# A change to a kernel

A Trainium2 kernel in raw Bass. Each change is traced through the code before it is run; then its result is given, and at the end why.

## The inputs

From the reference program:

~~~python
D_MODEL = 1024
BATCH = 1
SEQ = 512
DEPTH = 2
HEAD_DIM = 64
A_HEADS = 8
B_HEADS = 4
DILATED_CONFIGS = ((128, 1), (512, 4), (2048, 16))
MAX_WINDOW = 2048
Q_BLOCK = 128
A_WIDTH = A_HEADS * HEAD_DIM
B_QK_WIDTH = B_HEADS * 2 * HEAD_DIM
B_V_WIDTH = B_HEADS * 2 * HEAD_DIM
ATTN_IN = 3 * A_WIDTH + 2 * B_QK_WIDTH + B_V_WIDTH
ATTN_OUT = A_WIDTH + B_V_WIDTH
ATTN_SPLITS = (A_WIDTH, 2 * A_WIDTH, 3 * A_WIDTH, 3 * A_WIDTH + B_QK_WIDTH, 3 * A_WIDTH + 2 * B_QK_WIDTH)
LRU_WIDTH = D_MODEL
LRU_BLOCKS = 8
LRU_BLOCK_WIDTH = LRU_WIDTH // LRU_BLOCKS
LRU_C = 8.0
REC_CONV = 4
FFN_DIM = 3 * D_MODEL
FFN_CONV = 3
N_EVEN = (DEPTH + 1) // 2
N_ODD = DEPTH // 2
NORM_EPS = 1e-6
NEG_INF = -1e30
CHUNK = 64
A_HEADS_2 = 4
A_W = A_HEADS_2 * HEAD_DIM
A_LEFT_CHUNKS = 8
A_MAX_REL = 128
B_Q_LORA = 256
B_KV_LORA = 128
B_NOPE = 64
B_ROPE = 32
B_V = 64
ROPE_THETA = 10000.0
C_HEADS = 4
C_W = C_HEADS * HEAD_DIM
FORGET_BIAS_MEAN = 3.0
CONV_CH = 256
CONV_K = 31
N_BRANCH = 4
def setup_inputs(seed=0):
    out = dict(first_inputs(seed))
    for name, value in second_inputs(seed + 1).items():
        if name != "x":
            out[name + "_2"] = value
    return out
def setup_inputs(seed=0):
    import zlib
    import numpy as np
    out = dict(_drawn_inputs(seed))
    spreads = {}
    factors = {'a_q_norm': 8.0,
     'a_k_norm': 8.0,
     'b_q_norm': 3.624,
     'b_k_norm': 3.981,
     'b_sub_norm': 3.399,
     'b_lam_q1': 8.0,
     'rec_norm': 4.439,
     'rec_gate_a_b': 8.0,
     'rec_gate_x_b': 8.0,
     'ffn_conv_b': 4.51,
     'b_gate_2': 8.0,
     'rel_bias_2': 5.346,
     'g_q_lat_2': 8.0,
     'g_kv_lat_2': 8.0,
     'b_dw_2': 4.952,
     'g_conv_ln_2': 9.099,
     'b_conv_ln_2': 26.928,
     'b_forget_2': 34.472,
     'g_ffn_2': 2.755}
    for name, (base, spread) in spreads.items():
        noise = np.random.default_rng([zlib.crc32(name.encode()), seed]).standard_normal(out[name].shape)
        drawn = base * np.exp(spread * noise) if base else spread * noise
        out[name] = __import__('jax').numpy.asarray(drawn.astype(out[name].dtype))
    for name, factor in factors.items():
        out[name] = (out[name] * factor).astype(out[name].dtype)
    return out
~~~

## The kernel

This version passes the check below. Parts that the changes do not touch are left out, as marked.

~~~python
import math
from contextlib import ExitStack
import numpy as np
import concourse.bass as bass
from concourse import mybir
F32 = mybir.dt.float32
F32R = mybir.dt.float32r
I32 = mybir.dt.int32
ALU = mybir.AluOpType
ACT = mybir.ActivationFunctionType
P = 128
S = 512
NB = 4
SLAB = 1024
NSLAB = 470
NRAW = 3
NPAIR = 3
NTMP = 9
# ... lines 19 to 21 left out
class Engine:
    def __init__(self, sem):
        self.sem, self.n, self.log, self.seen = sem, 0, [], {}
    def wait(self, toks):
        for t in toks:
# ... lines 27 to 32 left out
            elif self.seen.get(t[0].name, 0) < t[1]:
                self.seen[t[0].name] = t[1]
                self.log.append(["wait", t[0], t[1]])
    def do(self, fn, *after, inc=True):
        self.wait(after)
        self.log.append(["op", fn, inc])
        self.n += bool(inc)
        return (self.sem, self.n)
    def mark(self):
        last = self.log[-1]
# ... lines 43 to 46 left out
    def dma(self, fn, sem, count, *after):
        self.wait(after)
        self.log.append(["dma", fn, sem])
        return (sem, count)
    def play(self, eng):
        for kind, a, b in self.log:
            if kind == "wait":
                eng.wait_ge(a, b)
            elif kind == "dma":
                a(eng).then_inc(b, 16)
# ... lines 57 to 60 left out
class Ring:
    def __init__(self, slots):
        self.slots, self.free, self.i = slots, [None] * len(slots), -1
    def take(self):
        self.i = (self.i + 1) % len(self.slots)
        return self.i, self.slots[self.i], self.free[self.i]
    def give(self, i, tok):
        self.free[i] = tok
# ... lines 69 to 86 left out
    blocks = np.zeros((P, P), np.float32)
# ... lines 88 to 110 left out
def program(nc, x_in, small_in, fixed_in, heads_in, rel_in, pos_in, out):
    lay, nsmall = small_layout()
    ctx = ExitStack()
    with ctx:
        def sb(name, shape, dt=F32):
            return ctx.enter_context(nc.sbuf_tensor(name, shape, dt))
        def sem(name):
            return ctx.enter_context(nc.semaphore(name))
# ... lines 119 to 123 left out
        small = sb("small", [P, nsmall])
# ... lines 125 to 133 left out
        rt = sb("rt", [P, S])
        with nc.sbuf_tensor("att", [P, 32, S], F32) as att:
            pass
        hid = sb("hid", [P, 32, S], F32R)
        banks = [ctx.enter_context(nc.psum_tensor(f"ps{i}", [P, S], F32)) for i in range(8)]
        T, V, A, G, Y = (Engine(sem(n)) for n in ("s_pe", "s_dve", "s_act", "s_pool", "s_sp"))
        s_slab = [sem(f"s_slab{i}") for i in range(NRAW)]
        s_in = [sem(f"s_in{i}") for i in range(5)]
# ... lines 142 to 146 left out
        blocks = common[:, 128:256]
# ... lines 148 to 150 left out
        one1024, one256, one128, one1 = (ones[:, i, :] for i in range(4))
        def col(name, i=0, p0=0, p1=P):
            at = lay[name][0] + i
            return small[p0:p1, at:at + 1]
        free = [None] * 8
        pieces = []
        st = {"slab": -1, "at": SLAB, "ready": 0}
# ... lines 158 to 164 left out
        def prepare(n):
            landed = (s_slab[n % NRAW], 16 * (n // NRAW + 1))
            old = slab_done[n - NPAIR] if n >= NPAIR else None
            src, hi, lo = raw[:, n % NRAW, :], w_hi[:, n % NPAIR, :], w_lo[:, n % NPAIR, :]
            t = A.do(lambda e: e.activation(hi, src, ACT.Copy), landed, old)
            t = G.do(lambda e: e.tensor_tensor(lo, src, hi.bitcast(F32), ALU.subtract), t)
            raw_done.append(t)
            w_tok.append(t)
            if n + NRAW < NSLAB:
                fetch(n + NRAW)
# ... lines 175 to 187 left out
        def split(src, pair, *after, eng=None):
            hi, lo = pair
            t = A.do(lambda e: e.activation(hi, src, ACT.Copy), *after)
            return (eng or V).do(lambda e: e.tensor_tensor(lo, src, hi.bitcast(F32), ALU.subtract), t)
        def parts(buf, k):
            return buf[:, 2 * k, :], buf[:, 2 * k + 1, :]
        def linear(bank, specs, rhs, toks):
            for k, spec in enumerate(specs):
                wh, wl, ready = weight(spec)
                rh, rl = rhs[k]
                for n, (w, x) in enumerate(((wh, rh), (wh, rl), (wl, rh))):
                    first, last = k == n == 0, k == len(specs) - 1 and n == 2
                    t = T.do(lambda e, w=w, x=x, first=first, last=last: e.matmul(
                        banks[bank][:], w, x, start=first, stop=last),
                        ready, toks[k], free[bank] if first else None, inc=last)
            return t
        def stat(bank, lhs, rhs, toks):
            for k, r in enumerate(rhs):
                t = T.do(lambda e, r=r, k=k: e.matmul(banks[bank][:], lhs, r, start=(k == 0),
# ... lines 207 to 215 stand in the diff
        V.do(lambda e: e.memset(ones[:, 1, :], 1.0 / 256))
        V.do(lambda e: e.memset(ones[:, 2, :], 1.0 / 128))
        V.do(lambda e: e.memset(ones[:, 3, :], 1.0))
        V.do(lambda e: e.memset(tiny[:, 0:1], EPS))
        t_ones = (V.sem, V.n)
        eps = tiny[:, 0:1]
        rtok = tiny[:, 10:14]
        bt_n = [0] * 4
        tr = Ring([tmp[:, i, :] for i in range(NTMP)])
        held = set()
        def take():
            while True:
                got = tr.take()
                if got[0] not in held:
                    return got
        def rstd(bank, t_ms, dst=None, more=None):
            i, b, f = take()
            t = A.do(lambda e: e.activation(b, banks[bank][:], ACT.Sqrt, bias=eps, scale=1.0), t_ms, f, t_ones)
            free[bank] = t
            t = V.do(lambda e: e.reciprocal(b if dst is None else dst, b), t, more)
            if dst is not None:
                tr.give(i, t)
            return i, b, t
        norm = {}
        def prepare_chunk(c, gname, g0, t_h, eng=None):
# ... lines 241 to 253 left out
            if eng is V:
                t2 = V.do(lambda e: e.tensor_tensor(b, hT[:, c, :], hT[:, c, :], ALU.mult), t_h, f)
            else:
                t2 = A.do(lambda e: e.activation(b, hT[:, c, :], ACT.Square), t_h, f)
# ... lines 258 to 260 left out
            if c:
                t2 = V.do(lambda e: e.tensor_tensor(acc, acc, b, ALU.add), t2, norm["t"])
# ... lines 263 to 265 left out
        def root():
            if norm["r"] is None:
                t = stat(7, one1024, [norm["acc"]], [[norm["t"], t_ones]])
                tr.give(norm["i"], t)
                held.discard(norm["i"])
                norm["r"] = rstd(7, t, dst=rt[:], more=norm.get("by_token"))[2]
            return norm["r"]
        def scaled(bank, t):
            return V.do(lambda e: e.tensor_tensor(banks[bank][:], banks[bank][:], rt[:], ALU.mult), t, root())
        def root_by_token():
            r = root()
            for b in range(NB):
                t = T.do(lambda e, b=b: e.matmul(banks[7][:, b:b + 1], rt[0:1, P * b:P * b + P], ones[0:1, 3, 0:1],
                                                 start=True, stop=True), r, t_ones, free[7] if b == 0 else None)
# ... lines 280 to 299 stand in the diff
            return free[bank]
        def copy_out(eng, dst, src, bank, t, scale=None, more=None):
            if eng is A:
                t = A.do(lambda e: e.activation(dst, src, ACT.Copy, scale=1.0 if scale is None else scale), t, more)
            elif scale is None:
                t = V.do(lambda e: e.tensor_copy(dst, src), t, more)
            else:
                t = V.do(lambda e: e.tensor_scalar(dst, src, scale, None, ALU.mult), t, more)
            free[bank] = t
            return t
        def residual(bank, c, t, h_tok):
            t = V.do(lambda e: e.tensor_tensor(hT[:, c, :], banks[bank][:], hT[:, c, :], ALU.add), t, h_tok[c])
            free[bank] = t
            h_tok[c] = t
# ... lines 314 to 320 left out
        def values(specs, rhs, width, dst_of, toks, bank0=0):
            for k, spec in enumerate(specs):
                wh, wl, ready = weight(spec, width)
                rh, rl = rhs[k]
                for b in range(NB):
                    for n, (x, w) in enumerate(((rh, wh), (rl, wh), (rh, wl))):
                        first, last = k == n == 0, k == len(specs) - 1 and n == 2
# ... lines 328 to 331 left out
            def copies(t_r):
                out_ = [copy_out(A if b % 2 else V, dst_of(b), banks[bank0 + b][:, 0:width], bank0 + b,
                                 (T.sem, base + b), scale=rtok[:, b:b + 1], more=t_r) for b in range(NB)]
# ... lines 335 to 343 left out
        def scores(i, lanes, tables, t_tables):
            w = P * (i + 1)
            toks = [None, None]
            for n in range(len(lanes[0][0])):
                for k, (mats, t_in) in enumerate(lanes):
                    q, kk = mats[n]
                    first, last = n == 0, n == len(mats) - 1
# ... lines 351 to 354 left out
            for k in range(2):
                s, pb, f = pr.take()
                mn, dn, rd = tcol(), tcol(), tcol()
                t = V.do(lambda e, pb=pb, mn=mn, k=k: e.tensor_tensor_reduce(
                    out=pb[:, 0:w], in0=banks[k][:, 0:w], in1=tables[k][:, 384 - P * i:512], scale=1.0, scalar=3.0e38,
                    op0=ALU.add, op1=ALU.min, accum_out=mn), toks[k], f, t_tables[k])
                free[k] = t
                t2 = A.do(lambda e, pb=pb, mn=mn, dn=dn: e.activation(
                    pb[:, 0:w], pb[:, 0:w], ACT.Exp, bias=mn, scale=-1.0, accum_out=dn), t)
                out_.append((s, pb, dn, rd, t2, t))
            return out_
        pt_free = [None, None]
        LAG = 3
        def attention(units, fill=(), span=None, vfill=()):
# ... lines 369 to 374 stand in the diff
            def ahead(n):
                u, i = blocks[n]
                unit = units[u]
                if i == 0:
                    if u == 0 and "load" in unit:
                        unit["load"]()
                    if "prep" in unit:
                        unit["prep"]()
                    if u + 1 < len(units) and "load" in units[u + 1]:
                        units[u + 1]["load"]()
                live[n] = scores(i, unit["lanes"], unit["tables"], unit["t_tables"])
                if i == NB - 1 and "release" in unit:
                    unit["release"]([x[5] for x in live[n]])
            def weigh(n):
                u, i = blocks[n]
                w = P * (i + 1)
                unit = units[u]
# ... lines 392 to 405 left out
            def turn(n):
                u, i = blocks[n]
                unit = units[u]
                turned = []
                for k, (s, pb, t) in enumerate(live.pop(n)):
                    bk = 2 + ((k + n) % 2 if "lam" in unit else k)
# ... lines 412 to 419 left out
                for k, bk, tt in turned:
                    dst = pt[:, k, 0:i + 1, P * i:P * i + P]
                    src = banks[bk][:, 0:P * (i + 1)].rearrange("p (j c) -> p j c", c=P)
                    more = pt_free[k] if i == 0 else None
                    if k == 0:
                        t = A.do(lambda e, dst=dst, src=src: e.activation(dst, src, ACT.Copy), tt, more)
                    else:
                        t = V.do(lambda e, dst=dst, src=src: e.tensor_copy(dst, src), tt, more)
                    free[bk] = t
                    unit.setdefault("pt", [[], []])[k].append(t)
                if i == NB - 1:
                    late.append(lambda: finish(unit))
            def finish(unit):
                n = 1 if "lam" in unit else 2
                dv = P // n
                for j in range(NB):
                    for k in range(n):
                        v = unit["values"](j, k)
                        t = T.do(lambda e, v=v, j=j, k=k: e.matmul(
# ... lines 439 to 448 stand in the diff
                    ahead(n)
                if 0 <= n - 1 < len(blocks):
                    weigh(n - 1)
                while vfill and nv - len(vfill) < (n + 1) * nv / len(blocks):
# ... lines 453 to 458 stand in the diff
            for src in sources:
                i = sum(bt_n) % len(bslots)
                bt_n[i] += 1
                dst = bslots[i]
                t = Y.dma(lambda e, dst=dst, src=src: e.dma_start(dst, src), s_bt[i], 16 * bt_n[i], bt_free[i])
                out_.append((i, dst, t))
            return out_
# ... lines 466 to 471 stand in the diff
        def mat(name, layer, c0, kn=8, segs=None, lead=()):
            return [(name, (layer,) + lead, P * k, segs or [(c0, c0 + P)]) for k in range(kn)]
        gq = tiny[:, 2:3]
        gqb = tiny[:, 3:4]
        t_gq = V.do(lambda e: e.tensor_scalar(gq, col("a_q_norm"), -0.125, None, ALU.mult), t_small)
        t_gq = V.do(lambda e: e.tensor_scalar(gqb, col("b_q_norm"), -0.125, None, ALU.mult), t_gq)
        lp, le, lam = tiny[:, 4:6], tiny[:, 6:8], tiny[:, 8:9]
        l0 = lay["lam"][0]
        V.do(lambda e: e.tensor_tensor(lp[:, 0:1], small[:, l0:l0 + 1], small[:, l0 + 1:l0 + 2], ALU.mult), t_small)
        t = V.do(lambda e: e.tensor_tensor(lp[:, 1:2], small[:, l0 + 2:l0 + 3], small[:, l0 + 3:l0 + 4], ALU.mult))
        t = T.do(lambda e: e.matmul(banks[6][:, 0:2], one1, lp, start=True, stop=True), t, t_ones)
        t = A.do(lambda e: e.activation(le, banks[6][:, 0:2], ACT.Exp), t)
        free[6] = t
        t = V.do(lambda e: e.tensor_tensor(lam, le[:, 1:2], le[:, 0:1], ALU.subtract), t)
        t_lam = V.do(lambda e: e.tensor_scalar(lam, lam, 0.2, None, ALU.subtract), t)
        va_copies = values(mat("attn_w_in", 0, 0, segs=[(1024, 1536)]), xr_, 512, lambda b: att[:, 16 + b, :], x_tok)
        t = root_by_token()
        va = va_copies(t)
# ... lines 490 to 506 stand in the diff
        y_tok = [None] * 8
        units = []
        extra = [take() for _ in range(2)]
        for e_ in extra:
            held.add(e_[0])
        bslots.extend([btab[:, 0, :], btab[:, 1, :], extra[0][1], extra[1][1]])
        bt_free[2], bt_free[3] = extra[0][2], extra[1][2]
        def tables_of(unit, sources):
            def load():
                unit["loaded"] = load_tables(sources)
            def prep():
                unit["tables"] = [x[1] for x in unit["loaded"]]
                unit["t_tables"] = [x[2] for x in unit["loaded"]]
            def release(toks):
                for (i, _, _), t in zip(unit["loaded"], toks):
                    bt_free[i] = t
            unit.update(load=load, prep=prep, release=release)
        def lane(q, k, p0, p1, toks):
            return [(att[p0:p1, q, :], att[p0:p1, k, :])], toks
# ... lines 526 to 531 stand in the diff
                     values=lambda j, k, c=c: att[:, 16 + j, 128 * c + 64 * k:128 * c + 64 * k + 64], t_v=va,
                     done=branch_done(y, y_tok, c))
            tables_of(u, [heads_in[2 * c], heads_in[2 * c + 1]])
# ... lines 535 to 541 stand in the diff
                     done=done)
            def load(u=u, h=h):
                u["loaded"] = load_tables([heads_in[8 + h]])
            def prep(u=u):
                u["tables"], u["t_tables"] = [u["loaded"][0][1]] * 2, [u["loaded"][0][2]] * 2
            def release(toks, u=u):
# ... lines 548 to 554 stand in the diff
        del bslots[2:]
        project_residual(lambda c: mat("attn_w_out", 0, P * c), y, y_tok, h_tok, "ffn_norm", 0)
        def conv_ffn(layer, gname, g0):
            x_tok = norm["x"]
            wc = lay["ffn_conv_w"][0] + 144 * layer
            bc = lay["ffn_conv_b"][0] + 48 * layer
            for part in range(2):
                toks = []
                for c in range(12 * part, 12 * part + 12):
                    res = []
                    for half in range(2):
                        ch = c + 24 * half
                        bank = (2 * c + half) % 6
                        t = scaled(bank, linear(bank, mat("ffn_w_up", layer, P * ch), xr_, x_tok))
# ... lines 569 to 571 left out
                        bias = small[:, bc + ch:bc + ch + 1]
                        t = A.do(lambda e, b=b, ps=ps, w=w, bias=bias: e.activation(b, ps[:], ACT.Identity, bias=bias,
                                                                                    scale=w[2]), t, f, t_small)
# ... lines 575 to 581 left out
                    tg = A.do(lambda e, bg=bg: e.activation(bg, bg, ACT.Gelu_apprx_tanh), tg)
# ... lines 583 to 601 left out
                                                         op0=ALU.add, op1=ALU.mult), t)
        x_tok = norm["x"]
        sp8, s1, s2, s3 = (sb(f"sp{i}", [P, 8])[:] for i in range(4))
        ap0 = lay["rec_a_param"][0]
        apar = small[:, ap0:ap0 + 8]
        t = V.do(lambda e: e.tensor_scalar(s1, apar, -1.0, None, ALU.mult), t_small)
        t = V.do(lambda e: e.tensor_tensor(s2, apar, s1, ALU.max), t)
        t = A.do(lambda e: e.activation(s2, s2, ACT.Exp, scale=-1.0), t)
        t = log1p_exp_neg(sp8, s2, (s3, sb("sp4", [P, 8])[:]), t)
        t = V.do(lambda e: e.scalar_tensor_tensor(out=sp8, in0=s1, scalar=0.0, in1=sp8, op0=ALU.max, op1=ALU.add), t)
        t_sp = V.do(lambda e: e.tensor_scalar(sp8, sp8, 2.0, None, ALU.mult), t)
        y_tok = [None] * 8
        y = [(hid[:, c, :], hid[:, 8 + c, :]) for c in range(8)]
        hb = sb("hb", [P, 16])
# ... lines 616 to 622 stand in the diff
            bg, bx = 2 * (c % 2), 2 * (c % 2) + 1
            tg = scaled(bg, linear(bg, mat("rec_w_in", 0, P * c), xr_, x_tok))
            t = scaled(bx, linear(bx, mat("rec_w_in", 0, 1024 + P * c), xr_, x_tok))
            m["tg"] = A.do(lambda e: e.activation(g, banks[bg][:], ACT.Gelu_apprx_tanh), tg)
            free[bg] = m["tg"]
            ps = banks[bx]
            w = [col("rec_conv_w", 4 * c + k) for k in range(4)]
            t = A.do(lambda e: e.activation(xc, ps[:], ACT.Identity, bias=col("rec_conv_b", c), scale=w[3]), t, t_small)
            for n in (1, 2, 3):
                t = V.do(lambda e, n=n: e.scalar_tensor_tensor(
                    out=xc[:, n:S], in0=ps[:, 0:S - n], scalar=w[3 - n], in1=xc[:, n:S], op0=ALU.mult, op1=ALU.add), t)
            free[bx] = t
            m["tx"] = t
            m["t"] = split(xc, parts(hid, 8 + c % 2), t)
        def rec_1(c):
            xc, m = att[:, 8 + c, :], rec[c]
            pair = parts(hid, 8 + c % 2)
            ta = linear(4, [("rec_gate_a_w", (0, c), 0, [(0, P)])], [pair], [m["t"]])
            ti = linear(5, [("rec_gate_x_w", (0, c), 0, [(0, P)])], [pair], [m["t"]])
            ir, r, f = gr.take()
            ta = A.do(lambda e: e.activation(r, banks[4][:], ACT.Tanh, bias=hb[:, c:c + 1], scale=0.5), ta, f, t_hb)
            free[4] = ta
# ... lines 645 to 675 stand in the diff
            for stage, lag in ((rec_0, 0), (rec_1, 1), (rec_2, 2), (rec_3, 3)):
                if 0 <= c - lag < 8:
                    stage(c - lag)
        project_residual(lambda c: mat("rec_w_out", 0, P * c), y, y_tok, h_tok, "ffn_norm", 8)
        conv_ffn(1, "g_mix", 0)
        r64 = slice(64, 128)
        i0, ang, f0 = take()
        i1, kk, f1 = take()
        t = V.do(lambda e: e.tensor_copy(kk[r64], rp[r64, :].bitcast(I32)), t_pos, f1)
        t = V.do(lambda e: e.tensor_scalar(ang[r64], kk[r64], ropec[r64, 0:1], None, ALU.mult), t, f0, t_common)
        t = V.do(lambda e: e.tensor_scalar(kk[r64], ang[r64], 1.0 / (2 * math.pi), ropec[r64, 1:2], ALU.mult, ALU.add), t)
        t = V.do(lambda e: e.tensor_scalar(kk[r64], kk[r64], 12582912.0, None, ALU.add), t)
        t = V.do(lambda e: e.tensor_scalar(kk[r64], kk[r64], -12582912.0, None, ALU.add), t)
        c1 = 6.28125
# ... lines 690 to 700 left out
        def rotate(bank, dst, t, scale, t_dst):
            i, a, f = take()
            j, b, g = take()
            t1 = V.do(lambda e: e.tensor_tensor(a[64:96], banks[bank][96:128, :], rp[96:128, :], ALU.mult), t, f, t_rope)
            t2 = V.do(lambda e: e.tensor_tensor(b[64:96], banks[bank][64:96, :], rp[64:96, :], ALU.mult), t, g)
# ... lines 706 to 716 left out
        uu = att[:, 22:24, :]
        dcon = att[:, 28:30, :]
        y2 = [(hid[:, 0, :], hid[:, 2, :]), (hid[:, 1, :], hid[:, 3, :]), parts(hid, 12), parts(hid, 13),
              (hid[:, 4, :], hid[:, 6, :]), (hid[:, 5, :], hid[:, 7, :]), parts(hid, 15), parts(hid, 14)]
        def second(layer):
            x_tok = norm["x"]
            copies = values(mat("w_in_2", layer, 0, segs=[(512, 768), (1696, 1952)]), xr_, 512, lambda b: att[:, 16 + b, :], x_tok)
            def copy_head(n, c0):
                bk = fill_bank.take()[1]
                t = linear(bk, mat("w_in_2", layer, c0), xr_, x_tok)
                tq[n] = free[bk] = V.do(lambda e: e.scalar_tensor_tensor(
                    out=att[:, n, :], in0=banks[bk][:], scalar=-0.125 if n % 4 < 2 else 1.0, in1=rt[:],
                    op0=ALU.mult, op1=ALU.mult), t, root())
            tq, tl, lt, qb, kb, tb, vb, tu, ta = {}, {}, [None] * 3, [None] * 4, [None] * 4, [None] * 4, [None] * 4, {}, []
# ... lines 731 to 737 stand in the diff
                    t = linear(bk, mat("w_in_2", layer, c0), xr_, x_tok)
                    b, q = att[:, 8 + n, :], att[:, 11 + n, :]
                    t = V.do(lambda e, b=b, bk=bk: e.tensor_tensor(b, banks[bk][:], rt[:], ALU.mult), t, root())
                    free[bk] = t
                    sq.append((b, t, q, A.do(lambda e, b=b, q=q: e.activation(q, b, ACT.Square), t)))
            def latent_norms():
# ... lines 744 to 751 stand in the diff
                    t = V.do(lambda e, r=r, g=g, b=b: e.scalar_tensor_tensor(
# ... lines 753 to 758 stand in the diff
                t = linear(bk, mat("w_in_2", layer, 0, segs=[(1952, 1956), 60, (1152, 1184), (1168, 1184), (1152, 1168)]),
                           xr_, x_tok)
                t = scaled(bk, t)
                i, b, f = take()
                held.add(i)
                fg["x"] = (i, b[0:4], V.do(lambda e: e.tensor_scalar(b[0:4], banks[bk][0:4, :],
                                                                     col("b_forget", layer, 0, 4), None, ALU.add), t, f))
                t_krot = rotate(bk, att[64:96, 12, :], t, None, [x[3] for x in sq] + [lt[2]])
                tb[0] = t_krot
                for h in range(1, 4):
                    tb[h] = A.do(lambda e, h=h: e.activation(att[64:96, 12 + h, :], att[64:96, 12, :], ACT.Copy), t_krot)
            def forget_steps():
                got = [take() for _ in range(5)]
                held.update(g[0] for g in got)
# ... lines 773 to 778 left out
                def step(eng, fn_, *after):
                    def go():
                        at["t"] = eng.do(fn_, at["t"], *after)
# ... lines 782 to 813 left out
            def b_query(h):
                bk = fill_bank.take()[1]
# ... lines 816 to 819 left out
                t2 = rotate(bk, att[64:96, 8 + h, :], t, sc, None)
                free[bk] = [t1, t2]
                qb[h] = [t1, t2]
            def b_key(h):
                bk = fill_bank.take()[1]
# ... lines 825 to 827 left out
            def b_values():
                wh, wl, ready = weight(("w_ukv_2", (layer,), 0, [(128 * h + 64, 128 * h + 128) for h in range(4)]), 256)
                rh, rl = lat[2]
                for half in range(2):
                    bk = fill_bank.take()[1]
# ... lines 833 to 840 left out
            def d_input(c):
                b1, b2 = fill_bank.take()[1], fill_bank.take()[1]
                t1 = linear(b1, mat("w_in_2", layer, 1956 + P * c), xr_, x_tok)
                t2 = scaled(b2, linear(b2, mat("w_in_2", layer, 2212 + P * c), xr_, x_tok))
                i, g, f = take()
                t2 = A.do(lambda e: e.activation(g, banks[b2][:], ACT.Tanh, scale=0.5), t2, f)
                free[b2] = t2
                t = V.do(lambda e: e.scalar_tensor_tensor(out=uu[:, c, :], in0=g, scalar=1.0, in1=banks[b1][:],
                                                          op0=ALU.add, op1=ALU.mult), t1, t2)
                free[b1] = t
                t = V.do(lambda e: e.scalar_tensor_tensor(out=uu[:, c, :], in0=uu[:, c, :], scalar=0.5, in1=rt[:],
                                                          op0=ALU.mult, op1=ALU.mult), t, root())
                tr.give(i, t)
                tu[c] = t
            y, y_tok = y2, [None] * 8
            def rel_tables(unit, h):
# ... lines 857 to 859 left out
                def prep():
                    unit["tables"], unit["t_tables"], unit["at"] = [], [], []
                    for i, src, t in unit["loaded"]:
                        ti, table, f = take()
# ... lines 864 to 866 left out
                            t, t_common, f)
                        bt_free[i] = t
                        unit["tables"].append(table)
                        unit["t_tables"].append(t)
                        unit["at"].append(ti)
                def release(toks):
                    for ti, t in zip(unit["at"], toks):
                        tr.give(ti, t)
                        held.discard(ti)
                unit.update(load=load, prep=prep, release=release)
            a_units = []
            for c in range(2):
                u = dict(lanes=[lane(c, 2 + c, 64 * k, 64 * k + 64, [tq[c], tq[2 + c]]) for k in range(2)],
                         values=lambda j, k, c=c: att[:, 16 + j, 128 * c + 64 * k:128 * c + 64 * k + 64], t_v=vac,
# ... lines 881 to 904 stand in the diff
                                                         256 * (j % 2) + 128 * c + 64 * k + 64]) for c in range(2)]
            attention(b_units, [lambda n=n, c0=c0: copy_head(n, c0) for n, c0 in
                                ((4, 1184), (6, 1440), (5, 1312), (7, 1568))], vfill=forget_steps() + taps[:28])
            acc_tok = [None] * 8
            def gated(n, c):
                acc = att[:, 8 + c, :]
                b1, b2 = fill_bank.take()[1], fill_bank.take()[1]
                tg = scaled(b1, linear(b1, mat("w_gate_2", layer, 1024 * n + P * c), xr_, x_tok))
                tp = linear(b2, [("w_branch_2", (layer, n), P * k, [(P * c, P * c + P)]) for k in range(2)],
                            y[2 * n:2 * n + 2], y_tok[2 * n:2 * n + 2])
                i, g, f = take()
                tg = A.do(lambda e: e.activation(g, banks[b1][:], ACT.Sigmoid, bias=col("b_gate", 32 * layer + 8 * n + c)),
                          tg, f)
                free[b1] = tg
                dst = acc if n == 0 else g
# ... lines 920 to 926 left out
            for c in range(2):
# ... lines 928 to 932 left out
                c_units.append(dict(lanes=lanes, tables=[m_causal] * 2, t_tables=[t_common] * 2, t_v=vac,
                                    done=branch_done(y, y_tok, 4 + c),
# ... lines 935 to 938 left out
            sq = []
            for c in range(2):
                b = dcon[:, c, :]
                t1 = V.do(lambda e, b=b: e.tensor_tensor(b, b, banks[4][:], ALU.subtract), t)
                i, q, f = take()
                t2 = A.do(lambda e, b=b, q=q: e.activation(q, b, ACT.Square), t1, f)
# ... lines 945 to 952 left out
            for c in range(2):
                b = dcon[:, c, :]
                t1 = V.do(lambda e, b=b: e.tensor_tensor(b, b, r, ALU.mult), t)
# ... lines 956 to 989 left out
        for layer in range(2):
            second(layer)
        t_r = root()
        done = []
# ... lines 994 to 1000 left out
        A.wait(done)
# ... lines 1002 to 1022 left out
    small = np.zeros((P, nsmall), np.float32)
# ... lines 1024 to 1069 left out
~~~

## The check

Each version is built for the chip and then run in the instruction-level simulator with its race detector on. The run must end, and the outputs must be finite and agree with the reference within bounds. A version can fail by a data race, a semaphore race, a deadlock, NaN or inf, wrong values, a read of memory that it has not written, or a refusal by the build. The simulator fills memory that was never written with NaN and refuses most reads of bytes that still belong to an earlier tile.

## Change 1, to the kernel above

~~~diff
--- before.py
+++ after.py
@@ -207,9 +207,9 @@
                                                       stop=(k == len(rhs) - 1)),
                          toks[k], free[bank] if k == 0 else None, inc=(k == len(rhs) - 1))
             return t
+        t_small = A.dma(lambda e: e.dma_start(small[:], small_in), s_in[0], 16)
         t_x = [A.dma(lambda e, q=q: e.dma_start(hT[:, 2 * q:2 * q + 2, :], x_in[:, 2 * q:2 * q + 2, :]), s_x[q], 16)
                for q in range(4)]
-        t_small = A.dma(lambda e: e.dma_start(small[:], small_in), s_in[0], 16)
         t_common = A.dma(lambda e: e.dma_start(common[:], fixed_in), s_in[1], 16)
         t_pos = A.dma(lambda e: e.dma_start(rp[64:128, :].bitcast(I32), pos_in.broadcast_to([64, S])), s_in[2], 16)
         V.do(lambda e: e.memset(ones[:, 0, :], 1.0 / 1024))
@@ -280,20 +280,34 @@
             norm["by_token"] = t
             free[7] = V.do(lambda e: e.tensor_copy(rtok, banks[7][:, 0:NB]), t, norm.get("rtok_read"))
             return free[7]
-        def head_norm(bank, t_q, gcol, dst, stat_bank, t_gain=None, group=None, pair=None):
-            i, sq, f = take()
-            t = A.do(lambda e: e.activation(sq, banks[bank][:], ACT.Square), t_q, f)
-            t = stat(stat_bank, blocks if group is None else group, [sq], [[t, t_common, t_ones]])
-            tr.give(i, t)
-            j, r, t = rstd(stat_bank, t)
-            dst = r if pair else dst
-            t = V.do(lambda e: e.scalar_tensor_tensor(out=dst, in0=banks[bank][:], scalar=gcol, in1=r,
-                                                      op0=ALU.mult, op1=ALU.mult), t, t_small, t_gain)
-            free[bank] = t
-            if pair:
-                t = split(r, pair, t)
-            tr.give(j, t)
-            return t
+        def norm_stages(src, t_in, gcol, dst=None, t_gain=None, group=None, pair=None, bank=None):
+            m = {}
+            def square():
+                i, b, f = take()
+                held.add(i)
+                m.update(i=i, b=b, t=A.do(lambda e: e.activation(b, src, ACT.Square), t_in, f))
+            def mean():
+                bk = fill_bank.take()[1]
+                t = stat(bk, blocks if group is None else group, [m["b"]], [[m["t"], t_common, t_ones]])
+                tr.give(m["i"], t)
+                held.discard(m["i"])
+                i, b, f = take()
+                held.add(i)
+                m.update(i=i, b=b, t=A.do(lambda e: e.activation(b, banks[bk][:], ACT.Sqrt, bias=eps, scale=1.0), t, f))
+                free[bk] = m["t"]
+            def apply():
+                b = m["b"]
+                t = V.do(lambda e: e.reciprocal(b, b), m["t"])
+                t = V.do(lambda e: e.scalar_tensor_tensor(out=b if pair else dst, in0=src, scalar=gcol, in1=b,
+                                                          op0=ALU.mult, op1=ALU.mult), t, t_in, t_small, t_gain)
+                if bank is not None:
+                    free[bank] = t
+                if pair:
+                    t = split(b, pair, t)
+                tr.give(m["i"], t)
+                held.discard(m["i"])
+                return t
+            return square, mean, apply
         fill_bank = Ring([5, 6, 7])
         def split_out(bank, pair, t):
             free[bank] = split(banks[bank][:], pair, t)
@@ -369,6 +383,7 @@
             blocks = [(u, i) for u in range(len(units)) for i in range(NB)]
             live = {}
             late = []
+            later = []
             fill, vfill = list(fill), list(vfill)
             span = span or len(blocks)
             nf, nv = len(fill), len(vfill)
@@ -439,10 +454,14 @@
                             banks[4][dv * k:dv * k + dv, P * j:S], v, pt[:, k, j, P * j:S], start=(j == 0), stop=True,
                             skip_group_check=(j > 0)), unit["pt"][k], unit["t_v"][j], free[4] if j == 0 else None)
                         pt_free[k] = t
-                unit["done"](t)
+                later.extend(unit["done"](t))
             for n in range(len(blocks) + LAG):
+                due = later[:1]
+                del later[:1]
                 if n >= LAG:
                     turn(n - LAG)
+                for stage in due:
+                    stage()
                 while fill and nf - len(fill) < (n + 1) * nf / span:
                     fill.pop(0)()
                 if n < len(blocks):
@@ -453,6 +472,8 @@
                     vfill.pop(0)()
             while late:
                 late.pop()()
+            for stage in later:
+                stage()
         bslots = []
         def load_tables(sources):
             out_ = []
@@ -466,6 +487,9 @@
         bt_free = [None] * 4
         h_tok = [t_x[c // 2] for c in range(8)]
         for c in range(8):
+            if c % 2 == 0 and st["ready"] < NPAIR:
+                prepare(st["ready"])
+                st["ready"] += 1
             prepare_chunk(c, "attn_norm", 0, h_tok[c], eng=(A, V)[c % 2])
         x_tok = norm["x"]
         xr_ = [parts(xs, k) for k in range(8)]
@@ -490,17 +514,34 @@
         vb = values(mat("attn_w_in", 0, 0, segs=[(2560, 3072)]), xr_, 512, lambda b: att[:, 20 + b, :], x_tok, 4)(t)
         qk = {}
         cols = [0, 128, 256, 384, 512, 640, 768, 896] + [1536 + 128 * i for i in range(8)]
-        def project_head(n):
-            def go():
-                _, bk, _ = fill_bank.take()
-                t = scaled(bk, linear(bk, mat("attn_w_in", 0, cols[n]), xr_, x_tok))
-                g = (gq, col("a_k_norm"), gqb, col("b_k_norm"))[n // 4]
-                _, bk2, _ = fill_bank.take()
-                qk[n] = head_norm(bk, t, g, att[:, n, :], bk2, t_gain=t_gq)
-            return go
+        heads_at = {}
+        def head_product(n):
+            _, bk, _ = fill_bank.take()
+            t = linear(bk, mat("attn_w_in", 0, cols[n]), xr_, x_tok)
+            g = (gq, col("a_k_norm"), gqb, col("b_k_norm"))[n // 4]
+            dst = att[:, n, :]
+            t = free[bk] = V.do(lambda e: e.tensor_tensor(dst, banks[bk][:], rt[:], ALU.mult), t, root())
+            heads_at[n] = norm_stages(dst, t, g, dst, t_gain=t_gq)
+            heads_at[n][0]()
+        def head_mean(n):
+            heads_at[n][1]()
+        def head_apply(n):
+            qk[n] = heads_at[n][2]()
         order = [n for c in range(4) for n in (c, 4 + c)] + [8 + n for c in range(4) for n in (c, 4 + c)]
-        for n in order[:4]:
-            project_head(n)()
+        for k in range(6):
+            if k < 4:
+                head_product(order[k])
+            if 1 <= k < 5:
+                head_mean(order[k - 1])
+            if k >= 2:
+                head_apply(order[k - 2])
+        def mean_and_apply(k):
+            if k < 16:
+                head_mean(order[k])
+            if k > 4:
+                head_apply(order[k - 1])
+        fill = [f for k in range(4, 17) for f in ((lambda k=k: head_product(order[k])), (lambda k=k: mean_and_apply(k)))]
+        del fill[-2]
         gs = tiny[:, 9:10]
         t_gs = V.do(lambda e: e.tensor_scalar(gs, col("b_sub_norm"), 0.8, None, ALU.mult), t_small)
         y = [(hid[:, 8 * (c // 4) + c % 4, :], hid[:, 8 * (c // 4) + 4 + c % 4, :]) for c in range(8)]
@@ -526,6 +567,7 @@
         def branch_done(y, tok, k):
             def done(t):
                 tok[k] = split_out(4, y[k], t)
+                return []
             return done
         for c in range(4):
             u = dict(lanes=[lane(c, 4 + c, 64 * k, 64 * k + 64, [lambda c=c: [qk[c], qk[4 + c]]]) for k in range(2)],
@@ -535,7 +577,11 @@
             units.append(u)
         for h in range(4):
             def done(t, h=h):
-                y_tok[4 + h] = head_norm(4, t, gs, None, fill_bank.take()[1], t_gain=t_gs, group=one128, pair=y[4 + h])
+                square, mean, apply = norm_stages(banks[4][:], t, gs, t_gain=t_gs, group=one128, pair=y[4 + h], bank=4)
+                def last():
+                    y_tok[4 + h] = apply()
+                square()
+                return [mean, last]
             u = dict(lanes=[lane(8 + h, 12 + h, 64 * k, 64 * k + 64, [lambda h=h: [qk[8 + h], qk[12 + h]]])
                             for k in range(2)],
                      values=lambda j, k, h=h: att[:, 20 + j, 128 * h:128 * h + 128], t_v=vb, lam=lam, t_lam=t_lam,
@@ -548,7 +594,7 @@
                 bt_free[u["loaded"][0][0]] = toks
             u.update(load=load, prep=prep, release=release)
             units.append(u)
-        attention(units, [project_head(n) for n in order[4:]], span=26)
+        attention(units, fill, span=26)
         for k, e_ in enumerate(extra):
             tr.give(e_[0], bt_free[2 + k])
             held.discard(e_[0])
@@ -616,7 +662,7 @@
         ga0, gx0 = lay["rec_gate_a_b"][0], lay["rec_gate_x_b"][0]
         V.do(lambda e: e.tensor_scalar(hb[:, 0:8], small[:, ga0:ga0 + 8], 0.5, None, ALU.mult))
         t_hb = V.do(lambda e: e.tensor_scalar(hb[:, 8:16], small[:, gx0:gx0 + 8], 0.5, None, ALU.mult))
-        gr = Ring([att[:, 20 + i, :] for i in range(8)])
+        gr = Ring([att[:, 20 + i, :] for i in range(12)])
         rec = [{} for _ in range(8)]
         def rec_0(c):
             g, xc, m = att[:, c, :], att[:, 8 + c, :], rec[c]
@@ -645,31 +691,32 @@
             ii, gi, f = gr.take()
             ti = A.do(lambda e: e.activation(gi, banks[5][:], ACT.Tanh, bias=hb[:, 8 + c:9 + c], scale=0.5), ti, f)
             free[5] = ti
-            t = V.do(lambda e: e.tensor_scalar(r, r, 1.0, sp8[:, c:c + 1], ALU.add, ALU.mult), ta, t_sp)
-            m["r"], m["gi"] = (ir, r, A.do(lambda e: e.activation(r, r, ACT.Tanh), t)), (ii, gi, ti)
+            t = A.do(lambda e: e.activation(r, r, ACT.Tanh, bias=sp8[:, c:c + 1], scale=sp8[:, c:c + 1]), ta, t_sp)
+            iu, u, f = gr.take()
+            m["u"] = (iu, u, A.do(lambda e: e.activation(u, r, ACT.Sqrt), t, f))
+            m["r"], m["gi"] = (ir, r, t), (ii, gi, ti)
         def rec_2(c):
             xc, m = att[:, 8 + c, :], rec[c]
-            (_, r, tr_), (_, gi, ti) = m["r"], m["gi"]
+            (_, r, tr_), (_, gi, ti), (_, u, tu_) = m["r"], m["gi"], m["u"]
             iq, q, f = take()
             held.add(iq)
-            t = V.do(lambda e: e.tensor_scalar(q, r, 0.5, 0.5, ALU.mult, ALU.add), tr_, f)
-            t = V.do(lambda e: e.reciprocal(q, q), t)
-            t = V.do(lambda e: e.tensor_tensor(q, r, q, ALU.mult), t)
-            t2 = V.do(lambda e: e.tensor_scalar(r, q, -1.0, 2.0, ALU.mult, ALU.add), t)
-            t2 = V.do(lambda e: e.tensor_tensor(r, r, q, ALU.mult), t2)
-            m["q"] = (iq, q, V.do(lambda e: e.tensor_scalar(q, q, -1.0, 1.0, ALU.mult, ALU.add), t2))
-            m["u"] = A.do(lambda e: e.activation(r, r, ACT.Sqrt, scale=0.25), t2)
+            t = V.do(lambda e: e.tensor_scalar(q, r, -1.0, -1.0, ALU.mult, ALU.add), tr_, f)
             m["x"] = V.do(lambda e: e.scalar_tensor_tensor(out=gi, in0=gi, scalar=1.0, in1=xc, op0=ALU.add, op1=ALU.mult),
                           ti, m["tx"])
+            t = V.do(lambda e: e.reciprocal(q, q), t)
+            m["v"] = V.do(lambda e: e.scalar_tensor_tensor(out=u, in0=u, scalar=-1.0, in1=q, op0=ALU.mult, op1=ALU.mult),
+                          t, tu_)
+            m["q"] = (iq, q, V.do(lambda e: e.scalar_tensor_tensor(out=q, in0=r, scalar=1.0, in1=q, op0=ALU.subtract,
+                                                                   op1=ALU.mult), t, m["v"]))
         def rec_3(c):
             g, xc, m = att[:, c, :], att[:, 8 + c, :], rec[c]
-            (ir, r, _), (ii, gi, _), (iq, q, tq) = m["r"], m["gi"], m["q"]
-            t = V.do(lambda e: e.tensor_tensor(gi, gi, r, ALU.mult), m["x"], m["u"])
+            (ir, r, _), (ii, gi, _), (iq, q, tq), (iu, u, _) = m["r"], m["gi"], m["q"], m["u"]
+            t = V.do(lambda e: e.tensor_tensor(gi, gi, u, ALU.mult), m["x"], m["v"])
             t = V.do(lambda e: e.tensor_tensor_scan(xc, q, gi, 0.0, ALU.mult, ALU.add), t, tq)
-            t = V.do(lambda e: e.tensor_tensor(q, xc, g, ALU.mult), t, m["tg"])
-            gr.give(ir, t)
-            gr.give(ii, t)
-            y_tok[c] = split(q, y[c], t)
+            for k in (ir, ii, iu):
+                gr.give(k, t)
+            t = G.do(lambda e: e.tensor_tensor(q, xc, g, ALU.mult), t, m["tg"])
+            y_tok[c] = split(q, y[c], t, eng=G)
             tr.give(iq, y_tok[c])
             held.discard(iq)
         for c in range(11):
@@ -731,7 +778,7 @@
             vac = copies(root_by_token())
             for n, c0 in enumerate([0, 128, 256, 384]):
                 copy_head(n, c0)
-            sq = []
+            sq, roots = [], []
             def latents():
                 for n, c0 in enumerate([768, 896, 1024]):
                     bk = fill_bank.take()[1]
@@ -744,8 +791,16 @@
                 bq, bkv = fill_bank.take()[1], fill_bank.take()[1]
                 t_q = stat(bq, one256, [sq[0][2], sq[1][2]], [sq[0][3], sq[1][3]])
                 t_kv = stat(bkv, one128, [sq[2][2]], [sq[2][3]])
-                iq, rq, t_rq = rstd(bq, t_q)
-                ik, rk, t_rk = rstd(bkv, t_kv)
+                for bk, t in ((bq, t_q), (bkv, t_kv)):
+                    i, b, f = take()
+                    held.add(i)
+                    t = free[bk] = A.do(lambda e, b=b, bk=bk: e.activation(b, banks[bk][:], ACT.Sqrt, bias=eps, scale=1.0),
+                                        t, f)
+                    roots.append((i, b, t))
+            def latent_parts():
+                (iq, rq, t_rq), (ik, rk, t_rk) = roots
+                t_rq = V.do(lambda e: e.reciprocal(rq, rq), t_rq)
+                t_rk = V.do(lambda e: e.reciprocal(rk, rk), t_rk)
                 for n in range(3):
                     r, tt, g = (rq, t_rq, col("g_q_lat", 2 * layer + n)) if n < 2 else (rk, t_rk, col("g_kv_lat", layer))
                     b, t = sq[n][:2]
@@ -753,6 +808,7 @@
                         out=b, in0=b, scalar=g, in1=r, op0=ALU.mult, op1=ALU.mult), tt, t)
                     tr.give(iq if n < 2 else ik, t)
                     lt[n] = split(b, lat[n], t)
+                held.difference_update((iq, ik))
             fg = {}
             def forget_and_rope():
                 bk = fill_bank.take()[1]
@@ -881,24 +937,28 @@
                          done=branch_done(y, y_tok, c))
                 rel_tables(u, 2 * c)
                 a_units.append(u)
-            fill = ([latents, lambda: d_input(0), latent_norms, lambda: d_input(1), forget_and_rope]
+            fill = ([latents, lambda: d_input(0), latent_norms, lambda: d_input(1), latent_parts, forget_and_rope]
                     + [lambda h=h: b_query(h) for h in range(4)] + [lambda h=h: b_key(h) for h in range(4)] + [b_values])
             attention(a_units, fill)
             cv = [None, None]
-            taps = []
-            for c in range(2):
+            used = [None] * 2
+            def conv_steps(c):
                 w = [col("w_dw", 62 * layer + 31 * c + k) for k in range(31)]
                 b = dcon[:, c, :]
-                def start(c=c, w=w, b=b):
+                def start():
                     cv[c] = V.do(lambda e: e.tensor_scalar(b, uu[:, c, :], w[30], col("b_dw", 2 * layer + c),
                                                            ALU.mult, ALU.add), tu[c], vb)
-                taps.append(start)
-                for n in range(1, 31):
-                    def tap(c=c, w=w, b=b, n=n):
-                        cv[c] = V.do(lambda e: e.scalar_tensor_tensor(
-                            out=b[:, n:S], in0=uu[:, c, 0:S - n], scalar=w[30 - n], in1=b[:, n:S], op0=ALU.mult,
-                            op1=ALU.add), cv[c])
-                    taps.append(tap)
+                def tap(n):
+                    cv[c] = V.do(lambda e: e.scalar_tensor_tensor(
+                        out=b[:, n:S], in0=uu[:, c, 0:S - n], scalar=w[30 - n], in1=b[:, n:S], op0=ALU.mult,
+                        op1=ALU.add), cv[c])
+                def apart(n):
+                    z = att[:, 30 + n % 2, 0:S - n]
+                    t = A.do(lambda e: e.activation(z, uu[:, c, 0:S - n], ACT.Copy, scale=w[30 - n]), used[n % 2], tu[c], vb)
+                    cv[c] = used[n % 2] = G.do(lambda e: e.tensor_tensor(b[:, n:S], b[:, n:S], z, ALU.add), t, cv[c])
+                return [start] + [lambda n=n: (tap, apart)[c](n) for n in range(1, 31)]
+            taps = conv_steps(0) + conv_steps(1)
+            taps = [f for pair in zip(taps[:31], taps[31:]) for f in pair]
             b_units = [dict(lanes=[lane(8 + h, 12 + h, 0, 96, [qb[h], kb[h]]) for h in (2 * c, 2 * c + 1)],
                             tables=[m_chunk] * 2, t_tables=[t_common] * 2, t_v=vb, done=branch_done(y, y_tok, 2 + c),
                             values=lambda j, k, c=c: att[:, 20 + j // 2, 256 * (j % 2) + 128 * c + 64 * k:
~~~

### Trace

1. Hunks in order.
- `t_small` DMA moves ahead of the `x_in` DMAs on A (`s_in[0]`).
- `head_norm` becomes three stages, `square`, `mean`, `apply` (tmp ring, `held`, `fill_bank` 5–7, `free`).
- `attention` gains `later`, run one stage per trip and drained at the end.
- `prepare` of slabs 0–2 is interleaved with `prepare_chunk`.
- Heads become `head_product`/`head_mean`/`head_apply` with a new `fill` list.
- `done` returns lists; the lam units stage their norm on bank 4.
- `gr` grows from 8 to 12 slots, att 20..31.
- `rec_1..3` get new algebra, a third ring slot `u`, and the final product and split on G.
- `latent_norms` is cut into two parts with `roots`.
- The conv taps of c=1 move to A plus G, with scratch att 30, 31.

2. `t_small`: own semaphore, one DMA, count 16. Every reader names `t_small` or sits behind one that did. Closed.

3. Early `prepare`: c = 0, 2, 4 call `prepare(0)`, `(1)`, `(2)`. At c = 6 `st["ready"]` is 3 and `< NPAIR` stops it. For n < 3 `old` is None and the pair slots n % 3 are distinct, so nothing is overwritten. Does a later weight prepare slab 0 again? The counter advances, and the printed `st` dict holds "ready" as the shared cursor. The first fetches and the body of `weight` are left out; nothing printed contradicts them.

4. `norm_stages` for a head. `head_product`: T fills bk, V writes att[:, n] with `t = free[bk] = V.do(...)`, so the bank is released at once. `square` on A waits that t. `mean` on T waits `m["t"]`, frees the square's slot with T's token, takes another slot, and A's Sqrt waits T. `apply` waits the Sqrt token and overwrites dst in place. Could V overwrite dst before Square has read it? Sqrt waits the statistic, which waits Square. Closed. Lambdas run later in `play`, but each captures locals bound once (`b`, `bk`, `dst`), and `stat` binds r by default argument. `blocks` in `mean` is lexically the matrix, not the local list in `attention`.

5. Order of heads. The prologue runs k = 0..5: product 0; product 1, mean 0; product 2, mean 1, apply 0; product 3, mean 2, apply 1; mean 3, apply 2; apply 3. All four are complete. Then `fill` has 26 entries for k = 4..16; `del fill[-2]` drops the product of `order[16]`, which does not exist, leaving 25. `mean_and_apply(16)` only applies 15. With nf = 25, span = 26, the pop rule gives n+1 entries after trip n for n ≤ 24. Unit u needs `qk[order[2u+1]]`, set by `mean_and_apply(2u+2)`: u = 2 is index 5, trip 5, needed at trip 8; u = 7 is index 24, trip 24, needed at trip 28. The pop precedes `ahead(n)`. No KeyError, no missing token.

6. tmp slots during this: two `extra`, at most two head slots plus a transient, and one from a lam norm; about six of 9. `take()` cannot spin forever.

7. `later` and bank 4. Does the next unit's first matmul read a stale `free[4]`? `apply` sets it. `finish` runs once per four blocks; `due` runs mean one trip after, `last` two trips after, before the next `finish`. After the loop `while late` finishes the final unit, then `for stage in later` completes it, so `y_tok[7]` is set before `project_residual`. All printed `done` functions return a list. In `apply`, V takes one PSUM input, banks[4], and b from SBUF, which is legal.

8. Aliasing: `att`'s context closes before `hid` is allocated, and the code's indices treat them as one place, so hid[k] may lie on att[k]. `y[4+h]` writes hid 8+h and 12+h, over q and k of its own unit. The scores that read them are earlier on T than the finish matmul whose token leads to the split, and the Trainium skill says matmuls complete in program order. Closed.

9. Ring `gr`, slots 20..31, inside 32. First use: r is written by A after `ta`, a T token, so every earlier T read of hid 28..31 has finished; `u`'s slot is written by A later still. Other users of those slots in `conv_ffn` are left out; those feeding its products are ahead of T's later matmuls. Reuse: `rec_1(c)` takes three slots, so c+4 reuses c's at trip c+5, while `rec_3(c)` gives at trip c+3. The give token is V's scan, after V's reads of r, gi and u; A's read of r in Sqrt is behind `tu_`, which `m["v"]` waited on. Closed.

10. Algebra. With T = tanh(sp8·x + sp8), a = (1−T)/(1+T). q = −(1+T), reciprocal −1/(1+T); v = −√T·q = √T/(1+T). The old value was ½√(1−a²), and 1−a² = 4T/(1+T)², so they agree. q = (T−1)·(−1/(1+T)) = a. Can Sqrt meet a negative? sp8 is a softplus times 2 and |x| ≤ 1, so the argument is at least 0 and 1+T is at least 1. The per-partition scale and bias are legal on A, and `t_sp` is waited for.

11. `rec_3` on G: operands q, xc, g are all SBUF. G waits the scan's t and `m["tg"]`. The split's A copy into hid[c], which may be g's bytes, waits G; the G subtraction into hid[8+c], xc's bytes, waits A. q is given back with `y_tok[c]`, G's token. Waits only point at operations emitted earlier, so no cycle follows.

12. Latents: `roots` holds two slots; `latent_parts` runs after `d_input(1)` and before `forget_and_rope`, which reads `lt[2]`, and before `b_query`. `iq` is last given at n = 1, after both readers, all on V. Unheld at the end. Held here: two tables, two roots and a transient, within 9.

13. Conv c=1. n = 1 writes att 31, n = 2 writes att 30, n = 3 writes att 31 again after `used[1]`, G's n=1 token. G waits A's t and `cv[1]`, first V's start, then itself. n = 30 ends on slot 30. Who else owns 30, 31? `y2[6]` is `parts(hid, 15)`, that pair. Its writer belongs to the branch after the convolution, whose printed `V.do(... b, b, banks[4][:] ...)` waits a statistic; the wait of that statistic on `cv` is left out. In layer 1, the previous layer's T reads precede `tu[1]`, which rests on a later T matmul. The latent buffers' places are left out, but `vb` is awaited too. uu being rewritten in layer 1 waits t2 on A, later than A's old reads. `Copy` with a column scale is legal on A.

14. Pairing: 31 + 31 steps zipped give 62, starts first, each chain in its order; `taps[:28]` still splits cleanly, since `cv` carries the chains across.

15. Weighing: no fault found. The riskiest new access is the scratch in att 30, 31 beside `y2[6]`; `used[n % 2], tu[c], vb` orders it on the writing side, with the left-out statistic on the other. Next is bank 4 held over two trips, closed by the spacing of four trips. The forecast is a pass.

Verdict before the run: it passes the check (chance of passing: 86 in 100).

### Result

The version passed the check.

## Why change 1 passed

A near version was refused by the build:

~~~text
ValueError: I-8783: Engine Pool is invalid for TensorScalarPtr instruction. Must be DVE. A scalar_tensor_tensor runs only on the Vector engine (DVE), and the compiler refuses the program. Use nc.vector.scalar_tensor_tensor
  line 1113, in kernel: pieces = program(nc, *args, out)
  line 1065, in program: block.gpsimd(G.play)
  line 58, in play: ins = a(eng)
  line 955, in <lambda>: cv[c] = eng.do(lambda e: e.scalar_tensor_tensor(
~~~

From that version to this one:

~~~diff
--- before.py
+++ after.py
@@ -942,19 +942,21 @@
             attention(a_units, fill)
             cv = [None, None]
-            taps = []
-            for c in range(2):
+            used = [None] * 2
+            def conv_steps(c):
                 w = [col("w_dw", 62 * layer + 31 * c + k) for k in range(31)]
                 b = dcon[:, c, :]
-                eng = (V, G)[c]
-                def start(c=c, w=w, b=b, eng=eng):
-                    cv[c] = eng.do(lambda e: e.tensor_scalar(b, uu[:, c, :], w[30], col("b_dw", 2 * layer + c),
+                def start():
+                    cv[c] = V.do(lambda e: e.tensor_scalar(b, uu[:, c, :], w[30], col("b_dw", 2 * layer + c),
                                                            ALU.mult, ALU.add), tu[c], vb)
-                taps.append(start)
-                for n in range(1, 31):
-                    def tap(c=c, w=w, b=b, n=n, eng=eng):
-                        cv[c] = eng.do(lambda e: e.scalar_tensor_tensor(
-                            out=b[:, n:S], in0=uu[:, c, 0:S - n], scalar=w[30 - n], in1=b[:, n:S], op0=ALU.mult,
-                            op1=ALU.add), cv[c])
-                    taps.append(tap)
+                def tap(n):
+                    cv[c] = V.do(lambda e: e.scalar_tensor_tensor(
+                        out=b[:, n:S], in0=uu[:, c, 0:S - n], scalar=w[30 - n], in1=b[:, n:S], op0=ALU.mult,
+                        op1=ALU.add), cv[c])
+                def apart(n):
+                    z = att[:, 30 + n % 2, 0:S - n]
+                    t = A.do(lambda e: e.activation(z, uu[:, c, 0:S - n], ACT.Copy, scale=w[30 - n]), used[n % 2], tu[c], vb)
+                    cv[c] = used[n % 2] = G.do(lambda e: e.tensor_tensor(b[:, n:S], b[:, n:S], z, ALU.add), t, cv[c])
+                return [start] + [lambda n=n: (tap, apart)[c](n) for n in range(1, 31)]
+            taps = conv_steps(0) + conv_steps(1)
             taps = [f for pair in zip(taps[:31], taps[31:]) for f in pair]
             b_units = [dict(lanes=[lane(8 + h, 12 + h, 0, 96, [qb[h], kb[h]]) for h in (2 * c, 2 * c + 1)],
~~~

The change moves work to other engines, and the convolution for c=1 is where the near version broke. Each of its taps multiplies by a per-partition column and adds.

The near version put the whole tap on `eng = (V, G)[c]`. The build refused it: "Engine Pool is invalid for TensorScalarPtr instruction. Must be DVE", at `cv[c] = eng.do(lambda e: e.scalar_tensor_tensor(`. The rule comes from the message: `scalar_tensor_tensor` runs only on the Vector engine.

In the passing version `tap` keeps that instruction on V for c=0. `apart` splits the c=1 tap: `A.do(... ACT.Copy, scale=w[30 - n])` does the multiply, and the ScalarE page allows a per-partition pointer scale. G then gets a plain `tensor_tensor` add, the instruction `prepare` also gives it. `start` is on V for both chunks.

The split needs scratch, and the code orders it. Slot `30 + n % 2` is rewritten only after `used[n % 2]`, the G add that read it two taps earlier. G waits for A's `t` and for `cv[c]`. The other new G work, in `rec_3`, is a `tensor_tensor` product and the subtraction of `split`, both waiting on tokens.

The trace in hindsight. Step 13 came nearest to the deciding place: it traced `used[n % 2]`, the slots 31, 30, 31 and the Copy with a column scale. It did not ask which instructions G accepts, the point on which the near version was refused; step 11 checked that G's operands lie in SBUF and what G waits for, and did not ask it either. The pass shows that the build accepts G's `tensor_tensor` in `apart` and `rec_3`. Steps 3, 9 and 13 leaned on left-out lines: the body of `weight`, parts of `conv_ffn`, and the statistic's wait on `cv`. Step 7 relied on where `late` is emptied inside the loop, which is also not printed. The run found no fault in those places in the simulator; no run on a chip is shown.

To carry over. When a change moves elementwise work from the Vector engine to Pool, check each instruction by name as well as its operands: `scalar_tensor_tensor` must stay on DVE, while the split into an ACT Copy with a column scale and a Pool `tensor_tensor` builds; its scratch must then be ordered by tokens.
